# A change to a kernel

A Trainium2 kernel in raw Bass. Each change is traced through the code before it is run; then its result is given, and at the end why.

## The inputs

From the reference program:

~~~python
D_MODEL = 1024
BATCH = 1
SEQ = 1024
DEPTH = 2
DEC_BATCH = 8
DEC_SEQ = 8
PAST_LEN = 2048
PAGE_SIZE = 128
CONV_DIM = D_MODEL // 4
CONV_GROUPS = 4
CONV_W = 3
HG_WIDTH = D_MODEL // 4
HG_HEADS = 4
HG_DK = HG_WIDTH // HG_HEADS
HG_DV = HG_WIDTH // HG_HEADS
HG_CHUNK = 64
ATT_WIDTH = D_MODEL // 2
HEAD_DIM = 64
N_HEADS = ATT_WIDTH // HEAD_DIM
N_KV = 4
KV_WIDTH = N_KV * HEAD_DIM
IDX_HEADS = 8
IDX_DIM = 32
TOPK_MAX = 256
Q_BLOCK = 128
MIX_WIDTH = CONV_DIM + HG_WIDTH + ATT_WIDTH
N_MEM = 256
X_HEADS = 4
X_HEAD_DIM = 128
X_WIDTH = X_HEADS * X_HEAD_DIM
D_FF = 4 * D_MODEL
ROPE_THETA = 10000.0
LN_EPS = 1e-5
DN_ALPHA = (2 * DEPTH) ** 0.25
DN_BETA = (8 * DEPTH) ** -0.25
SPLIT_SIZES = (CONV_DIM, CONV_DIM, CONV_DIM, HG_WIDTH, HG_WIDTH, HG_WIDTH, HG_WIDTH,
               ATT_WIDTH, KV_WIDTH, KV_WIDTH, IDX_HEADS * IDX_DIM, IDX_DIM, IDX_HEADS)
SPLIT_POINTS = tuple(int(s) for s in np.cumsum(SPLIT_SIZES)[:-1])
N_IN = sum(SPLIT_SIZES)
F32 = jnp.float32
~~~

The reference program's inputs, by name, type and shape:

~~~text
x_prompt: float32 [1, 1024, 1024]
x_sample: float32 [8, 8, 1024]
cache_k: float32 [2, 160, 128, 4, 64]
cache_v: float32 [2, 160, 128, 4, 64]
cache_kidx: float32 [2, 160, 128, 32]
state_hgrn: float32 [2, 8, 4, 64, 64]
state_conv: float32 [2, 8, 2, 256]
cache_mem_k: float32 [2, 8, 256, 4, 128]
cache_mem_v: float32 [2, 8, 256, 4, 128]
page_table: int32 [8, 16]
mem_prompt: float32 [1, 256, 1024]
w_in: float32 [2, 1024, 3112]
w_conv: float32 [2, 3, 256]
hg_lb_logits: float32 [2, 256]
hg_norm: float32 [2, 256]
w_out: float32 [2, 1024, 1024]
ln1_g: float32 [2, 1024]
ln1_b: float32 [2, 1024]
w_xq: float32 [2, 1024, 512]
w_xk: float32 [2, 1024, 512]
w_xv: float32 [2, 1024, 512]
w_xo: float32 [2, 512, 1024]
ln2_g: float32 [2, 1024]
ln2_b: float32 [2, 1024]
w_up: float32 [2, 1024, 4096]
w_down: float32 [2, 4096, 1024]
ln3_g: float32 [2, 1024]
ln3_b: float32 [2, 1024]
~~~

## The kernel

This version passes the check below. Parts that the changes do not touch are left out, as marked.

~~~python
from contextlib import ExitStack, contextmanager
import concourse.bass as bass
from concourse import mybir
F32 = mybir.dt.float32
F32R = mybir.dt.float32r
BF16 = mybir.dt.bfloat16
U8 = mybir.dt.uint8
I32 = mybir.dt.int32
ALU = mybir.AluOpType
ACT = mybir.ActivationFunctionType
AX = mybir.AxisListType.X
P = 128
D = 1024
DEPTH = 2
SEQ = 1024
DB, DT = 8, 8
NS = DB * DT
TOK = SEQ + NS
NT = SEQ // P + 1
# ... lines 20 to 24 left out
HD, NKV, NH = 64, 4, 8
# ... lines 26 to 34 left out
EPS = 1e-5
# ... lines 36 to 39 left out
LEVELS = [64, 32, 16, 8, 4, 2, 1]
# ... lines 41 to 61 left out
        self.eng, self.sem, self.n = eng, sem, 0
    def mark(self, ins):
        self.n += 1
        ins.then_inc(self.sem, 1)
    def wait(self):
        self.eng.wait_ge(self.sem, self.n)
# ... lines 68 to 70 left out
def rows(t):
    return P if t < NT - 1 else NS
def build(nc, i, o):
    ctx = ExitStack()
    with ctx:
# ... lines 76 to 84 left out
        kvrow = ctx.enter_context(nc.sbuf_tensor("kv_rows", [P, DB * NPG], I32))
        ps = ctx.enter_context(nc.psum_tensor("ps", [P, 8 * 512], F32))
        sems, stacks, rest = [], [ctx], {}
        s_kit = ctx.enter_context(nc.semaphore("cached_kidx"))
        s_kvp = [ctx.enter_context(nc.semaphore(f"kv_gathered{n}")) for n in range(3)]
        def sem(name):
            s = stacks[-1].enter_context(nc.semaphore(name))
            sems.append(s)
            return s
        def at(region, off, *dims):
            n = 1
            for x in dims:
                n *= x
            base = (OFF[region] if isinstance(region, str) else region) + off
            if base < NHEAD:
                v = ar[:, base:base + n]
            else:
                v = rest["f32"][:, base - NHEAD:base - NHEAD + n]
            if len(dims) == 2:
                v = v.rearrange("p (a b) -> p a b", a=dims[0])
            if len(dims) == 3:
                v = v.rearrange("p (a b c) -> p a b c", a=dims[0], b=dims[1])
            if len(dims) == 4:
                v = v.rearrange("p (a b c d) -> p a b c d", a=dims[0], b=dims[1], c=dims[2])
            return v
        def cs(name):
            return cst[:, CST[name][0]:CST[name][1]]
        def bank(n, w=512):
            return ps[:, n * 512:n * 512 + w]
        def tcol(t):
            return slice(t * P, t * P + rows(t))
# ... lines 116 to 121 left out
        lb, oml = small[:, 4:6], small[:, 6:8]
        eps_t = small[:, 8:9]
# ... lines 124 to 151 left out
                dve.tensor_copy(cst16[:, :], at("A", 0, NCST16)).then_inc(s_cn, 1)
                dve.wait_ge(s_cn, 17)
                dve.tensor_copy(cst16[NS:P, 128 + TOK:], at("A", 0, NCST16)[0:NS, 128 + TOK:])
                dve.tensor_copy(msk[:, :], at("A", NCST16, NMASK))
# ... lines 156 to 216 left out
        with nc.Block() as block:
            @block.sync
            def _(sp):
                X = at("X", 0, NT, D)
# ... lines 221 to 232 left out
def topk(e, dve, ch):
    S, M = e["at"]("S", 0, SOFF + SW), e["at"]("M", 0, 2304 + SW)
# ... lines 235 to 266 left out
    def mark():
        count(ALU.is_gt)
        ch(dve.tensor_scalar(miss, cnt, -1.0, float(TOPK), ALU.mult, ALU.add))
        ch(dve.tensor_scalar(miss, miss, BIG, None, ALU.mult))
        for i, (off, w, moff) in enumerate(sel):
            x, u, t16 = S[:, off:off + w], M16[:, moff:moff + w], tie[:, 0:w]
            ch.mark(dve.tensor_scalar(u, x, thr[:, i:i + 1], BIG, ALU.is_lt, ALU.mult))
            ch(dve.tensor_scalar(t16, x, thr[:, i:i + 1], BIG, ALU.is_equal, ALU.mult))
            ch(dve.tensor_tensor_scan(x, t16, t16, 0.0, ALU.add, ALU.max))
            if i == n - 1:
                ch(dve.tensor_copy(other[NS:P, 0:1], x[0:NS, w - 1:w]))
                ch(dve.tensor_tensor(miss[NS:P, i:i + 1], miss[NS:P, i:i + 1], other[NS:P, 0:1], ALU.subtract))
            ch(dve.scalar_tensor_tensor(t16, x, miss[:, i:i + 1], t16, ALU.is_gt, ALU.mult))
            ch(dve.tensor_tensor(u, u, t16, ALU.max))
    return find, mark
def for_pages(eng, e, first, load, until=None):
# ... lines 283 to 306 left out
def index_block(e):
    nc, i, o, at, bank, tcol, sem, layer = (e[k] for k in ("nc", "i", "o", "at", "bank", "tcol", "sem", "layer"))
    ident, w_idx, ps = e["ident"], e["w_idx"], e["ps"]
    X = at("X", 0, NT, D)
# ... lines 311 to 313 left out
    QKI = at("C", 0, 3, TOK)
# ... lines 315 to 324 left out
    S = at("S", 0, SOFF + SW)
# ... lines 326 to 341 left out
    with nc.Block() as block:
# ... lines 343 to 361 left out
        def _(pe):
# ... lines 363 to 427 left out
            def sample_score(n):
# ... lines 429 to 434 left out
                for rr_ in range(2):
                    part = slice(64 * rr_, 64 * rr_ + 64)
# ... lines 437 to 510 left out
        def _(dve):
# ... lines 512 to 517 left out
            ch(dve.tensor_copy(e["lb"], e["lb_tab"][:, bass.ds(layer, 1), :].rearrange("p l c -> p (l c)")))
            ch(dve.tensor_scalar(e["oml"], e["lb"], -1.0, 1.0, ALU.mult, ALU.add))
# ... lines 520 to 522 left out
            def add(n):
# ... lines 524 to 575 left out
            for pb in range(4):
                for hq in range(4):
                    dst = QB[32 * pb:32 * pb + 32].rearrange("p g (i x y q) -> p g i x y q", i=2, x=2, y=4)
                    src = QKI[32 * hq:32 * hq + 32, 0:2, SEQ:TOK].rearrange("p x (g b q) -> p g x b q", g=2, b=4)
# ... lines 580 to 588 left out
HG_GROUPS = [(0, 3), (3, 6), (6, 9)]
def second(x, m):
    if not m:
        return x
    if len(x.shape) == 2:
        return x.rearrange("p (n a m) -> p n a m", a=2, m=m)[:, :, 1, :]
    return x.rearrange("p c (n a m) -> p c n a m", a=2, m=m)[:, :, :, 1, :]
def mixer_block(e):
    nc, i, o, at, bank, tcol, sem, layer = (e[k] for k in ("nc", "i", "o", "at", "bank", "tcol", "sem", "layer"))
    ident, par, ps = e["ident"], e["par"], e["ps"]
# ... lines 599 to 604 left out
    CH, CB, CC, GQ = (at("C", n * 2 * TOK, 2, TOK) for n in range(4))
    GF, GG = CH, CC
    nU = 2 * (SEQ + 2)
    UP = at("U", 0, 2, SEQ + 2)
    US = at("U", nU, 2, DB, DT + 2)
    GI = at("G", 0, NT, 256)
    w0 = par[:, 0:6].rearrange("p (j c) -> p j c", j=3)
    hgn = par[:, 6:8]
    cst0 = par[:, 8:8 + 4 * DB].rearrange("p (c b j) -> p c b j", c=2, b=DB)
    s_wl = e["s_wl"]
    s_fp, s_fe, s_up, s_ue, s_rp, s_re, s_rot = (sem(n) for n in (
        "feat_done", "feat_copied", "tok_done", "tok_copied", "rot_turned", "rot_copied", "rotated"))
    s_krd = [sem(f"k_rows_out{n}") for n in range(2)]
# ... lines 618 to 643 stand in the diff
        for gg, (ta, tb) in enumerate(HG_GROUPS):
            for nn in range(8):
                for t in range(ta, tb):
# ... lines 647 to 652 stand in the diff
            for n, (c0, w) in enumerate(WBLK):
                if n >= 2:
                    if n == 2:
                        sp.wait_ge(s_fp, 4)
                    if n == 3:
                        sp.wait_ge(s_fp, 8)
                    if n == 4:
                        sp.wait_ge(s_up, NT)
                    if n == 5:
                        sp.wait_ge(s_up, 2 * NT)
# ... lines 663 to 676 left out
            sp.wait_ge(s_cv, 1)
# ... lines 678 to 696 left out
        def _(pe):
# ... lines 698 to 714 left out
            def turn(n, t, chunks):
# ... lines 716 to 747 left out
            na = 0
            def heads_att(t, lhs, rhs, c0, m):
                nonlocal na
                R = rows(t)
                if na >= 2:
                    pe.wait_ge(s_ad, na - 1)
# ... lines 754 to 797 stand in the diff
                    for h in range(4):
                        c, hh = h // 2, h % 2
                        ins = pe.matmul(bank(7)[64 * hh:64 * hh + 64, c * HD:(c + 1) * HD],
                                        KHT[:, t % 2, h * HD:(h + 1) * HD], GI[:, t, h * HD:(h + 1) * HD],
# ... lines 802 to 824 stand in the diff
                        if n:
# ... lines 826 to 844 stand in the diff
            dst = [CH, CB, CC, GQ, GF, GG]
            nf = [0]
            def feat():
                f = nf[0]
                nf[0] += 1
                act.wait_ge(s_fp, f + 1)
                if f == 8:
                    act.wait_ge(s_cu, 1)
                act.copy(dst[f // 2][:, f % 2, :], ps[:, (f % 2) * 1536:(f % 2) * 1536 + TOK]).then_inc(s_fe, 1)
            def turned(n, t, chunks):
                act.wait_ge(s_rp, n + 1)
                src = bank(n % 2, chunks * P).rearrange("p (c s) -> p c s", c=chunks)[:, :, 0:rows(t)]
                if chunks == 2:
                    act.copy(kT[:, :, tcol(t)], src).then_inc(s_re, 1)
                else:
                    act.mul(qT[:, :, tcol(t)], src, -(HD ** -0.5)).then_inc(s_re, 1)
            for _ in range(8):
                feat()
            for n in range(2):
                for t in range(NT):
                    u, R = NT * n + t, rows(t)
                    act.wait_ge(s_up, u + 1)
                    if u >= 2:
                        act.wait_ge(s_rot, u - 1)
                    if n == 0:
                        act.copy(V[0:R, t, :], bank(6 + u % 2)[0:R, 256:512])
                        act.copy(zk[0:R, u % 2, 0:256], bank(6 + u % 2)[0:R, 0:256]).then_inc(s_ue, 1)
                    else:
                        act.copy(zk[0:R, u % 2, :], bank(6 + u % 2)[0:R, :]).then_inc(s_ue, 1)
                    if t >= 2:
                        turned(NT * n + t - 2, t - 2, 2 + 2 * n)
                for t in (NT - 2, NT - 1):
                    turned(NT * n + t, t, 2 + 2 * n)
# ... lines 878 to 880 left out
            act.activation(GF, GF, ACT.Sigmoid).then_inc(s_sg, 1)
            for t in range(NT):
                u, R = 2 * NT + t, rows(t)
                act.wait_ge(s_up, u + 1)
# ... lines 885 to 928 stand in the diff
            ch = chains(e, pool, "pool")
            ch.mark(pool.memset(UP[:, :, 0:2], 0.0))
# ... lines 931 to 933 left out
            for c in range(2):
                ch.mark(pool.tensor_tensor(UP[:, c, 2:], CH[:, c, 0:SEQ], CC[:, c, 0:SEQ], ALU.mult))
                ins = pool.tensor_tensor(US[:, c, :, 2:], CH[:, c, SEQ:TOK].rearrange("p (b s) -> p b s", b=DB),
                                         CC[:, c, SEQ:TOK].rearrange("p (b s) -> p b s", b=DB), ALU.mult)
                ch(ins)
            pool.engine_nop().then_inc(s_cu, 1)
            def rotate(n, t, w):
# ... lines 941 to 961 left out
                else:
# ... lines 963 to 975 left out
                    pool.engine_nop().then_inc(s_rot, 1)
# ... lines 977 to 980 left out
            for c in range(2):
                for part in range(3):
                    a = 512 * part
                    if part < 2:
                        dst, src, n = CB[:, c, a:a + 512], lambda j: UP[:, c, a + j:a + j + 512], 512
                    else:
                        dst, src, n = (CB[:, c, SEQ:TOK].rearrange("p (b s) -> p b s", b=DB),
# ... lines 988 to 991 left out
                    ch(pool.tensor_scalar(a0, src(0), w0[:, 0, c:c + 1], None, ALU.mult))
                    ch(pool.tensor_scalar(a1, src(1), w0[:, 1, c:c + 1], None, ALU.mult))
                    ch(pool.tensor_tensor(a0, a0, a1, ALU.add))
                    ch(pool.tensor_scalar(a1, src(2), w0[:, 2, c:c + 1], None, ALU.mult))
                    ch(pool.tensor_tensor(a0, a0, a1, ALU.add))
                    ch(pool.tensor_tensor(dst, dst, a0, ALU.mult))
            pool.engine_nop().then_inc(s_cv, 1)
# ... lines 999 to 1063 stand in the diff
            ch = chains(e, dve, "dve")
            find, mark = topk(e, dve, ch)
            ch.mark(dve.tensor_scalar(e["krow"], e["krow"], float(NPHYS * ID), None, ALU.add))
            find()
            mark()
            ch.mark(dve.tensor_scalar(M16[:, 0:P], e["causal"], -1.0, None, ALU.mult))
# ... lines 1070 to 1082 stand in the diff
                    ch.mark(dve.tensor_tensor(KH[:, c, v].rearrange("p (n m) -> p n m", m=m),
# ... lines 1084 to 1154 stand in the diff
    ident, ident16 = e["ident"], e["ident16"]
    qT, kT, V = at("X", 0, 4, TOK), at("X", 4 * TOK, 2, TOK), at("X", 6 * TOK, NT, 256)
    YT = at("A", 0, KC, TOK)
    M16 = at("M", 0, 2304 + SW).bitcast(BF16)
    KV = [[at(*x, NPG // 2, 512) for x in half] for half in (
        (("W", 0), ("W", 4096)), (("C", 0), ("C", 4096)), (("X", 0), ("S", 0)))]
    Pb, PT = at("S", 0, 3, 2, SEQ), at("G", 0, 4, 512)
# ... lines 1162 to 1169 left out
    for n, (t, c) in enumerate(units):
        W = (t + 1) * P
# ... lines 1172 to 1182 left out
    s_kp = e["s_kvp"]
# ... lines 1184 to 1195 left out
    with nc.Block() as block:
# ... lines 1197 to 1214 left out
        def _(pe):
            def scores(ci):
# ... lines 1217 to 1220 left out
                for hh in range(2):
                    part = slice(64 * hh, 64 * hh + 64)
# ... lines 1223 to 1225 left out
            def turn(q):
# ... lines 1227 to 1233 left out
            def values(q):
                n, tiles = groups[q]
                t, c = units[n]
                pe.wait_ge(s_ga, q + 1)
                if c == 0 and t >= 2 and q == groups_of[n][0]:
                    pe.wait_ge(s_ye, t - 1)
                for k, (j, hh) in enumerate(tiles):
                    kv = 2 * (c // 2) + hh
                    ins = pe.matmul(bank(6 + t % 2)[64 * hh:64 * hh + 64, c * P:(c + 1) * P],
                                    V[:, j, kv * HD:(kv + 1) * HD], PT[:, q % 4, k * P:(k + 1) * P],
                                    start=(j == 0), stop=(j == t), skip_group_check=True)
                ins.then_inc(s_pv, 1)
# ... lines 1246 to 1337 left out
        def _(act):
            def exp(n, hh):
                t, c = units[n]
                W = (t + 1) * P
# ... lines 1342 to 1472 left out
        sem = e["sem"]
        self.in_, self.var, self.root, self.unit, self.ready = (
            sem(name + x) for x in ("_params", "_var", "_root", "_unit", "_ready"))
        self.st = e["stat"][:, 40:64].rearrange("p (a b) -> p a b", a=2)
# ... lines 1477 to 1482 left out
        R, k = rows(t), t % 2
# ... lines 1484 to 1491 left out
        R, k = rows(t), t % 2
# ... lines 1493 to 1497 left out
        R, k = rows(t), t % 2
# ... lines 1499 to 1507 left out
        R = rows(t)
# ... lines 1509 to 1514 left out
def out_block(e):
    nc, i, o, at, bank, tcol, sem, layer = (e[k] for k in ("nc", "i", "o", "at", "bank", "tcol", "sem", "layer"))
    ident, ps = e["ident"], e["ps"]
    X, YT = at("X", 0, NT, D), at("A", 0, KC, TOK)
# ... lines 1519 to 1527 left out
    s_op, s_oa, s_ht, s_he = (sem(n) for n in ("out_done", "out_added", "h_turned", "h_copied"))
# ... lines 1529 to 1637 left out
def cross_block(e):
    nc, i, o, at, bank, tcol, sem, layer = (e[k] for k in ("nc", "i", "o", "at", "bank", "tcol", "sem", "layer"))
    ident, ps = e["ident"], e["ps"]
    X, HT = at("X", 0, NT, D), at("A", 0, KC, TOK)
# ... lines 1642 to 1654 left out
    s_sk, s_sv = [sem(f"mem_keys{n}") for n in range(4)], [sem(f"mem_values{n}") for n in range(4)]
    s_qp, s_qe, s_qm = (sem(n) for n in ("xq_done", "xq_copied", "xq_masked"))
    s_sp, s_sb, s_mx, s_ex, s_pn, s_tp, s_te, s_pv, s_pe, s_xp, s_xa, s_ht, s_he, s_vb = (sem(n) for n in (
        "xs_done", "xs_batch", "xs_max", "xs_exp", "xp_scaled", "xp_turned", "xp_copied", "xo_done", "xo_copied",
        "xproj_done", "xproj_added", "h2_turned", "h2_copied", "xv_batch"))
# ... lines 1660 to 1729 left out
            def values(t):
                pe.wait_ge(s_te, t + 1)
                if t:
                    pe.wait_ge(s_pe, t)
                if t < NT - 1:
                    for h in range(XH):
                        for a in range(2):
                            ins = pe.matmul(bank(4)[:, h * P:(h + 1) * P], MV[:, a, h * P:(h + 1) * P],
                                            PT[:, 2 * h + a, :], start=(a == 0), stop=(a == 1))
                    ins.then_inc(s_pv, 1)
                else:
                    for b in range(DB):
                        pe.wait_ge(s_sv[b % 4], 16 * (b // 4 + 1))
                        for h in range(XH):
                            for a in range(2):
                                ins = pe.matmul(bank(4)[:, h * P + b * DT:h * P + (b + 1) * DT],
                                                SV[b % 4][:, a, h * P:(h + 1) * P],
                                                PT[:, 2 * h + a, b * DT:(b + 1) * DT], start=(a == 0), stop=(a == 1))
                        ins.then_inc(s_vb, 1)
# ... lines 1749 to 1871 left out
    nc, i, o, at, bank, tcol, sem, layer = (e[k] for k in ("nc", "i", "o", "at", "bank", "tcol", "sem", "layer"))
    ps = e["ps"]
# ... lines 1874 to 1887 left out
    s_ub, s_rl, s_sq, s_qh, s_ql, s_dn, s_ad = (sem(n) for n in (
        "up_halves", "up_relu", "u_squared", "u_high", "u_low", "down_done", "down_added"))
# ... lines 1890 to 2131 left out
    ins = {k: nc.dram_tensor("in_" + k, v.shape, mybir.dt.from_np(v.dtype), kind="ExternalInput").ap()
           for k, v in arrays.items()}
# ... lines 2134 to 2144 left out
~~~

## The check

Each version is built for the chip and then run in the instruction-level simulator with its race detector on. The run must end, and the outputs must be finite and agree with the reference within bounds. A version can fail by a data race, a semaphore race, a deadlock, NaN or inf, wrong values, a read of memory that it has not written, or a refusal by the build. The simulator fills memory that was never written with NaN and refuses most reads of bytes that still belong to an earlier tile.

## Change 1, to the kernel above

~~~diff
--- before.py
+++ after.py
@@ -618,26 +618,31 @@
     s_qs, s_kd, s_tk = sem("hg_qk_scaled"), sem("hg_end_diff"), sem("topk_tiles_done")
     s_cu, s_cv, s_co = (sem(n) for n in ("conv_u", "conv_done", "mix_out"))
     s_hin, s_oa = sem("hg_state_in"), sem("hg_sample_att_o")
-    s_sg, s_lf, s_kk, s_b, s_D, s_E, s_G = (sem(n) for n in (
-        "hg_sigmoid", "hg_logf", "hg_gate", "hg_cumsum", "hg_diff", "hg_exp", "hg_level"))
+    s_sg, s_lf, s_kk, s_b, s_E, s_G = (sem(n) for n in (
+        "hg_sigmoid", "hg_logf", "hg_gate", "hg_cumsum", "hg_exp", "hg_level"))
+    s_D = [sem(f"hg_diff{c}") for c in range(2)]
+    s_kx, s_e0, s_gg, s_nv, s_nl = (sem(n) for n in (
+        "hg_end_exp", "hg_start_exp", "hg_gate_out", "hg_mean_sq", "hg_mean_sq_log"))
     s_hz, s_ap, s_ad, s_kp, s_ke, s_pp, s_sv, s_op, s_oe = (sem(n) for n in (
         "hg_zeroed", "hg_att", "hg_att_kept", "hg_k_turned", "hg_k_copied", "hg_update", "hg_state", "hg_o", "hg_o_copied"))
     s_vb, s_n1, s_n2, s_n3, s_n4 = (sem(n) for n in ("hg_v_spread", "hg_sq", "hg_sum", "hg_rs", "hg_norm"))
-    BB = at("W", 0, 2, TOK)
+    BB = at("S", 2 * TOK, 2, TOK)
+    KH = at("W", 0, 2, TOK)
     QT = at("W", 2 * TOK, 2, TOK)
-    KH = at("W", 4 * TOK, 2, TOK)
-    S0 = at("W", 6 * TOK, DB, 2, HD)
-    VB = at("W", 6 * TOK + 1024, DB, HD)
+    S0 = at("W", 4 * TOK, DB, 2, HD)
+    VB = at("S", 2 * TOK, 4, DB, HD)
     E0 = at("A", 4 * TOK, 2, TOK)
-    GL = [at("A", 6 * TOK, 2, 384), at("S", 2 * TOK, 2, 384), at("A", 6 * TOK + 768, 2, 384)]
+    GL = [at("C", 0, 2, 384), at("S", 4 * TOK, 2, 384), at("C", 768, 2, 384)]
+    VT = [at("C", 1536, 2, P), at("C", 1792, 2, P)]
     KK = at("S", 0, 2, TOK)
     YT = at("A", 0, KC, TOK)
-    att = at("U", 0, 4, 512)
-    slot = lambda t: t % 3 if t < NT - 1 else 3
-    KHT = at("S", 2 * TOK + 768, 2, 256)
+    KHT = at("W", 7552, 2, 256)
     lvl = lambda n: e["msk"][:, n * P:(n + 1) * P]
+    def att(t):
+        k = t % 6 if t < NT - 1 else 6
+        return at("U", 512 * k, 512) if k < 4 else at("W", 6016 + 512 * (k - 4), 512)
     def st(n):
-        return (at("U", 2048, 2, 64), at("W", 6 * TOK + 1536, 2, 64))[n % 2]
+        return (at("U", 2048, 2, 64), at("W", 5888, 2, 64))[n % 2]
     zk, rk, tr = at("G", 0, 2, 512), at("G", 1024, 2, 512), at("S", SOFF + SW, 2, 512)
     def products_until(g, n):
         c = 0
@@ -647,6 +652,33 @@
                     c += not (t == NT - 1 and nn and LEVELS[nn - 1] >= DT)
                 if (gg, nn) == (g, n):
                     return c
+    def level_view(L, x, c0):
+        g, n = (L - 1) // 7, (L - 1) % 7 + 1
+        ta, tb = HG_GROUPS[g]
+        m = LEVELS[n - 1]
+        ww = min(tb * P, TOK) - ta * P if m < DT or g < 2 else 2 * P
+        return [x[:, c, c0:c0 + ww].rearrange("p (n a m) -> p n a m", a=2, m=m) for c in range(2)]
+    def diff(eng, ch, L, c):
+        g, n = (L - 1) // 7, (L - 1) % 7 + 1
+        m = LEVELS[n - 1]
+        if L > 3:
+            eng.wait_ge(s_ap, products_until((L - 4) // 7, (L - 4) % 7 + 1))
+        out, b = level_view(L, GL[L % 3], 0)[c], level_view(L, BB, HG_GROUPS[g][0] * P)[c]
+        nb = b.shape[1]
+        ref = b[:, :, 0, m - 1:m].broadcast_to([P, nb, m])
+        ch.mark(eng.tensor_tensor(out[:, :, 0, :], ref, b[:, :, 0, :], ALU.subtract))
+        ch.mark(eng.tensor_tensor(out[:, :, 1, :], b[:, :, 1, :], ref, ALU.subtract))
+        ch.wait()
+        eng.engine_nop().then_inc(s_D[c], 1)
+    slots = [(g, n) for g in range(3) for n in range(8)]
+    work = {k: [] for k in range(len(slots) + 6)}
+    for g, (ta, tb) in enumerate(HG_GROUPS):
+        first, stride = (8 * g + 9, 2) if g < 2 else (8 * g + 8, 1)
+        for k, t in enumerate(range(ta, tb)):
+            for job, d in (("turn", 0), ("out", 1), ("norm", 2), ("unit", 3 if g == 2 else 4)):
+                work[first + stride * k + d].append((job, t))
+    todo = lambda k, *kinds: [t for job in kinds for what, t in work[k] if what == job]
+    nlev = lambda k: 7 * slots[k][0] + slots[k][1] if k < len(slots) and slots[k][1] else None
     with nc.Block() as block:
         @block.sync
         def _(sp):
@@ -754,44 +786,59 @@
                 cols = slice(t * P - c0, t * P - c0 + R)
                 for h in range(4):
                     c, hh = h // 2, h % 2
-                    part = slice(64 * hh, 64 * hh + 64)
-                    ins = pe.matmul(second(bank(2 * (na % 2) + hh)[0:R, c * P:c * P + R], m), lhs[part, c, cols],
+                    part, a = slice(64 * hh, 64 * hh + 64), 1024 * (na % 2) + 512 * hh + 256 * c
+                    ins = pe.matmul(second(ps[0:R, a:a + R], m), lhs[part, c, cols],
                                     second(rhs[part, c, cols], m), start=True, stop=True)
                 ins.then_inc(s_ap, 1)
                 na += 1
-            def tile_out(t):
+            def turn_k(t):
                 R = rows(t)
-                if t >= 1:
+                if t == 0:
+                    pe.wait_ge(s_qs, 1)
+                else:
                     pe.wait_ge(s_ke, t)
+                if squared:
+                    pe.wait_ge(s_nv, squared)
+                    pe.wait_ge(s_nl, squared)
                 for c in range(2):
                     ins = pe.transpose(bank(4)[0:R, c * P:(c + 1) * P], KH[:, c, tcol(t)], ident)
                 ins.then_inc(s_kp, 1)
-                if t:
+            def tile_out(t):
+                R = rows(t)
+                pe.wait_ge(s_ad, products_until(t // 3, 7))
+                if t == 0:
+                    pe.wait_ge(s_hin, 16)
+                else:
                     pe.wait_ge(s_sv, t)
                     pe.wait_ge(s_oe, t)
+                def values(c, hh):
+                    h, part = 2 * c + hh, slice(64 * hh, 64 * hh + 64)
+                    return pe.matmul(bank(5 + hh)[part, c * P:c * P + R], GI[0:R, t, h * HD:(h + 1) * HD],
+                                     att(t)[0:R, hh * 256 + c * P:hh * 256 + c * P + R],
+                                     start=True, stop=False, skip_group_check=True)
                 for c in range(2):
-                    for hh in range(2):
-                        h, part = 2 * c + hh, slice(64 * hh, 64 * hh + 64)
-                        out = bank(5 + hh)[part, c * P:c * P + R]
-                        if hh == 0 and c and t == NT - 1:
-                            pe.wait_ge(s_oa, 2)
-                        ins = pe.matmul(out, GI[0:R, t, h * HD:(h + 1) * HD],
-                                        att[0:R, slot(t), hh * 256 + c * P:hh * 256 + c * P + R],
-                                        start=True, stop=False, skip_group_check=True)
-                        if t < NT - 1:
-                            ins = pe.matmul(out, st(t)[part, c, :], QT[part, c, tcol(t)], start=False, stop=True,
-                                            skip_group_check=True)
-                    if t == NT - 1:
-                        ins.then_inc(s_oa, 1)
-                        pe.wait_ge(s_oa, 2 * c + 1)
+                    if t < NT - 1:
+                        for hh in range(2):
+                            values(c, hh)
                         for hh in range(2):
                             part = slice(64 * hh, 64 * hh + 64)
-                            for b in range(DB):
-                                ins = pe.matmul(bank(5 + hh)[part, c * P + b * DT:c * P + (b + 1) * DT],
-                                                S0[part, b, c, :], QT[part, c, SEQ + b * DT:SEQ + (b + 1) * DT],
-                                                start=False, stop=(b == DB - 1), skip_group_check=True)
-                        if c == 0:
-                            ins.then_inc(s_oa, 1)
+                            ins = pe.matmul(bank(5 + hh)[part, c * P:c * P + R], st(t)[part, c, :],
+                                            QT[part, c, tcol(t)], start=False, stop=True, skip_group_check=True)
+                        continue
+                    if c:
+                        pe.wait_ge(s_oa, 2)
+                    for hh in range(2):
+                        ins = values(c, hh)
+                    ins.then_inc(s_oa, 1)
+                    pe.wait_ge(s_oa, 2 * c + 1)
+                    for hh in range(2):
+                        part = slice(64 * hh, 64 * hh + 64)
+                        for b in range(DB):
+                            ins = pe.matmul(bank(5 + hh)[part, c * P + b * DT:c * P + (b + 1) * DT],
+                                            S0[part, b, c, :], QT[part, c, SEQ + b * DT:SEQ + (b + 1) * DT],
+                                            start=False, stop=(b == DB - 1), skip_group_check=True)
+                    if c == 0:
+                        ins.then_inc(s_oa, 1)
                 ins.then_inc(s_op, 1)
                 pe.wait_ge(s_ke, t + 1)
                 if t < NT - 1:
@@ -802,23 +849,32 @@
                                         start=True, stop=True)
                     ins.then_inc(s_pp, 1)
                 else:
+                    pe.wait_ge(s_vb, 4)
                     for c in range(2):
                         for hh in range(2):
                             h = 2 * c + hh
-                            pe.wait_ge(s_vb, h + 1)
-                            ins = pe.matmul(bank((7, 4)[c])[64 * hh:64 * hh + 64, :],
+                            ins = pe.matmul(bank((7, 0)[c])[64 * hh:64 * hh + 64, :],
                                             KHT[0:NS, t % 2, h * HD:(h + 1) * HD],
-                                            VB[0:NS].rearrange("p b v -> p (b v)"), start=True, stop=True)
-                            ins.then_inc(s_pp, 1)
-            for g, (ta, tb) in enumerate(HG_GROUPS):
-                for n in range(8):
+                                            VB[0:NS, h].rearrange("p b v -> p (b v)"), start=True, stop=True)
+                    ins.then_inc(s_pp, 1)
+            def mean_square(t):
+                R = rows(t)
+                pe.wait_ge(s_n1, t + 1)
+                pe.wait_ge(s_ke, turned)
+                if t:
+                    pe.wait_ge(s_nv, t)
+                    pe.wait_ge(s_nl, t)
+                pe.matmul(bank(4)[:, 256:512].rearrange("p (c s) -> p c s", c=2)[:, :, 0:R], e["cs"]("heads"),
+                          QT[:, :, tcol(t)], start=True, stop=True).then_inc(s_n2, 1)
+            turned = squared = 0
+            pe.wait_ge(s_kk, 1)
+            for k in range(len(work)):
+                if k < len(slots):
+                    g, n = slots[k]
+                    ta, tb = HG_GROUPS[g]
                     m = LEVELS[n - 1] if n else 0
                     if n:
                         pe.wait_ge(s_G, 7 * g + n)
-                    else:
-                        pe.wait_ge(s_kk, 1)
-                        if g == 0:
-                            pe.wait_ge(s_hz, 1)
                     for t in range(ta, tb):
                         if t == NT - 1 and m >= DT:
                             continue
@@ -826,19 +882,16 @@
                             heads_att(t, GL[(7 * g + n) % 3], GL[(7 * g + n) % 3], ta * P, m)
                         else:
                             heads_att(t, KK, GQ, 0, 0)
-                pe.wait_ge(s_ad, na)
-                if g == 0:
-                    pe.wait_ge(s_qs, 1)
-                    pe.wait_ge(s_hin, 16)
-                for t in range(ta, tb):
+                if k == len(slots):
+                    pe.wait_ge(s_ad, na)
+                for t in todo(k, "turn"):
+                    turn_k(t)
+                    turned = t + 1
+                for t in todo(k, "out"):
                     tile_out(t)
-            pe.wait_ge(s_n1, 1)
-            pe.wait_ge(s_sv, NT)
-            for n in range(2):
-                for a, b in ((0, 512), (512, 1024), (1024, TOK)):
-                    ins = pe.matmul(ps[:, n * 1536 + a:n * 1536 + b], e["cs"]("heads"), QT[:, n, a:b],
-                                    start=True, stop=True)
-            ins.then_inc(s_n2, 1)
+                for t in todo(k, "norm"):
+                    mean_square(t)
+                    squared = t + 1
         @block.scalar
         def _(act):
             ch = chains(e, act, "act")
@@ -885,44 +938,60 @@
                 act.copy(GI[0:R, t, :], bank(6 + u % 2, 256)[0:R, :]).then_inc(s_ue, 1)
             act.wait_ge(s_kk, 1)
             act.activation(GF, GF, ACT.Ln).then_inc(s_lf, 1)
+            act.preload_act_table_set("natural_log_exp_and_others")
+            def level(L):
+                g, n = (L - 1) // 7, (L - 1) % 7 + 1
+                ta, tb = HG_GROUPS[g]
+                ww = min(tb * P, TOK) - ta * P if LEVELS[n - 1] < DT or g < 2 else 2 * P
+                x = GL[L % 3][:, :, 0:ww]
+                act.wait_ge(s_D[0], L)
+                act.wait_ge(s_D[1], L)
+                act.activation(x, x, ACT.Exp).then_inc(s_E, 1)
             feat()
+            level(1)
             feat()
-            act.wait_ge(s_b, 1)
-            act.activation(E0, BB, ACT.Exp).then_inc(s_E, 1)
             act.wait_ge(s_kd, 1)
-            act.activation(KH, KH, ACT.Exp).then_inc(s_E, 1)
-            for g, (ta, tb) in enumerate(HG_GROUPS):
-                w = min(tb * P, TOK) - ta * P
-                for n in range(1, 8):
-                    ww = w if LEVELS[n - 1] < DT or g < 2 else 2 * P
-                    x = GL[(7 * g + n) % 3][:, :, 0:ww]
-                    act.wait_ge(s_D, 7 * g + n)
-                    act.activation(x, x, ACT.Exp).then_inc(s_E, 1)
-                if g == 2:
+            act.activation(KH, KH, ACT.Exp).then_inc(s_kx, 1)
+            act.wait_ge(s_fp, 12)
+            act.activation(E0, BB, ACT.Exp).then_inc(s_e0, 1)
+            def k_turned(t):
+                R = rows(t)
+                act.wait_ge(s_kp, t + 1)
+                if t >= 2:
+                    act.wait_ge(s_pp, t - 1)
+                act.copy(KHT[0:R, t % 2, :], bank(4, 256)[0:R, :]).then_inc(s_ke, 1)
+            def o_copied(t):
+                R = rows(t)
+                act.wait_ge(s_op, t + 1)
+                for hh in range(2):
+                    part = slice(64 * hh, 64 * hh + 64)
+                    src = bank(5 + hh, 256)[part].rearrange("p (c s) -> p c s", c=2)[:, :, 0:R]
+                    ins = act.activation(QT[part, :, tcol(t)], src, ACT.Square)
+                    if hh:
+                        ins.then_inc(s_n1, 1)
+                    ins = act.copy(YT[part, 2:4, tcol(t)], src)
+                ins.then_inc(s_oe, 1)
+            def root(t):
+                x = KH[:, :, tcol(t)]
+                act.wait_ge(s_n2, t + 1)
+                ins = act.activation(x, bank(4)[:, 256:512].rearrange("p (c s) -> p c s", c=2)[:, :, 0:rows(t)], ACT.Ln,
+                                     bias=e["eps_t"], scale=1.0 / HD)
+                ins.then_inc(s_nl, 1)
+                act.wait_ge(s_nl, t + 1)
+                act.activation(x, x, ACT.Exp, scale=-0.5).then_inc(s_n3, 1)
+            for k in range(len(work)):
+                if k + 1 < len(slots) and slots[k + 1][1] and k:
+                    level(nlev(k + 1))
+                for t in todo(k, "turn"):
+                    k_turned(t)
+                for t in todo(k, "out"):
+                    o_copied(t)
+                for t in todo(k, "norm"):
+                    root(t)
+                if k == 7:
                     act.wait_ge(s_fe, 12)
                     act.activation(GG, GG, ACT.Sigmoid).then_inc(s_sg, 1)
-                for t in range(ta, tb):
-                    R = rows(t)
-                    act.wait_ge(s_kp, t + 1)
-                    if t >= 2:
-                        act.wait_ge(s_pp, t - 1)
-                    act.copy(KHT[0:R, t % 2, :], bank(4, 256)[0:R, :]).then_inc(s_ke, 1)
-                    act.wait_ge(s_op, t + 1)
-                    for hh in range(2):
-                        part = slice(64 * hh, 64 * hh + 64)
-                        ins = act.copy(YT[part, 2:4, tcol(t)],
-                                       bank(5 + hh, 256)[part].rearrange("p (c s) -> p c s", c=2)[:, :, 0:R])
-                    ins.then_inc(s_oe, 1)
-            act.wait_ge(s_oe, NT)
-            act.activation(QT, YT[:, 2:4, :], ACT.Square).then_inc(s_n1, 1)
-            act.wait_ge(s_n2, 1)
-            for n in range(2):
-                ins = act.activation(E0[:, n, :], ps[:, n * 1536:n * 1536 + TOK], ACT.Identity,
-                                     bias=e["eps_t"], scale=1.0 / HD)
-                ch.mark(ins)
-            ch.wait()
-            ch(act.activation(KH, E0, ACT.Ln))
-            act.activation(KH, KH, ACT.Exp, scale=-0.5).then_inc(s_n3, 1)
+                    act.preload_act_table_set("natural_log_exp_and_others")
             keep(e, ch, "act")
         @block.gpsimd
         def _(pool):
@@ -999,65 +1068,46 @@
             pool.wait_ge(s_co, 64)
             ch(pool.memset(st(0), 0.0))
             pool.memset(at("U", 0, 2048), 0.0).then_inc(s_hz, 1)
-            pool.wait_ge(s_sg, 1)
-            pool.wait_ge(s_tk, 1)
-            ch(pool.tensor_scalar(KK, GF, -1.0, 1.0, ALU.mult, ALU.add))
-            for c in range(2):
-                ch.mark(pool.tensor_scalar(KK[:, c, :], KK[:, c, :], e["oml"][:, c:c + 1], None, ALU.mult))
-                ch.mark(pool.tensor_scalar(GF[:, c, :], GF[:, c, :], e["oml"][:, c:c + 1], e["lb"][:, c:c + 1],
-                                           ALU.mult, ALU.add))
-            ch.wait()
-            pool.engine_nop().then_inc(s_kk, 1)
+            def mult(L):
+                g, n = (L - 1) // 7, (L - 1) % 7 + 1
+                out, kk, q = (level_view(L, x, c0) for x, c0 in (
+                    (GL[L % 3], 0), (KK, HG_GROUPS[g][0] * P), (GQ, HG_GROUPS[g][0] * P)))
+                pool.wait_ge(s_E, L)
+                for c in range(2):
+                    ch.mark(pool.tensor_tensor(out[c][:, :, 0, :], out[c][:, :, 0, :], kk[c][:, :, 0, :], ALU.mult))
+                    ch.mark(pool.tensor_tensor(out[c][:, :, 1, :], out[c][:, :, 1, :], q[c][:, :, 1, :], ALU.mult))
+                ch.wait()
+                pool.engine_nop().then_inc(s_G, 1)
             pool.wait_ge(s_b, 1)
-            for g, (ta, tb) in enumerate(HG_GROUPS):
-                w = min(tb * P, TOK) - ta * P
-                def views(n, x, c0):
-                    m = LEVELS[n - 1]
-                    ww = w if m < DT or g < 2 else 2 * P
-                    return [x[:, c, c0:c0 + ww].rearrange("p (n a m) -> p n a m", a=2, m=m) for c in range(2)]
-                def diff(n):
-                    m = LEVELS[n - 1]
-                    L = 7 * g + n
-                    if L == 2:
-                        pool.wait_ge(s_fp, 12)
-                        pool.wait_ge(s_up, 3 * NT)
-                    if L > 3:
-                        pool.wait_ge(s_ap, products_until((L - 4) // 7, (L - 4) % 7 + 1))
-                    out, b = views(n, GL[L % 3], 0), views(n, BB, ta * P)
+            diff(pool, ch, 1, 1)
+            diff(pool, ch, 2, 1)
+            mult(1)
+            pool.wait_ge(s_fp, 12)
+            pool.wait_ge(s_up, 3 * NT)
+            pool.memset(at("W", 6016, 1536), 0.0).then_inc(s_hz, 1)
+            for k in range(len(work)):
+                L = nlev(k)
+                if L and L + 2 <= 21:
+                    diff(pool, ch, L + 2, 1)
+                if L and L + 1 <= 21:
+                    mult(L + 1)
+                if k == len(slots) - 1:
+                    pool.wait_ge(s_D[0], 21)
+                    pool.wait_ge(s_D[1], 21)
+                    for h in range(4):
+                        pool.tensor_tensor(VB[0:NS, h],
+                                           GI[0:NS, NT - 1, h * HD:(h + 1) * HD].unsqueeze(1).broadcast_to([NS, DB, HD]),
+                                           e["cs"]("batch")[0:NS].unsqueeze(2).broadcast_to([NS, DB, HD]), ALU.mult
+                                           ).then_inc(s_vb, 1)
+                if k == 8:
+                    pool.wait_ge(s_sg, 2)
                     for c in range(2):
-                        nb = b[c].shape[1]
-                        ref = b[c][:, :, 0, m - 1:m].broadcast_to([P, nb, m])
-                        ch.mark(pool.tensor_tensor(out[c][:, :, 0, :], ref, b[c][:, :, 0, :], ALU.subtract))
-                        ch.mark(pool.tensor_tensor(out[c][:, :, 1, :], b[c][:, :, 1, :], ref, ALU.subtract))
+                        ch.mark(pool.tensor_scalar(GG[:, c, :], GG[:, c, :], hgn[:, c:c + 1], None, ALU.mult))
                     ch.wait()
-                    pool.engine_nop().then_inc(s_D, 1)
-                def mult(n):
-                    out, k, q = views(n, GL[(7 * g + n) % 3], 0), views(n, KK, ta * P), views(n, GQ, ta * P)
-                    for c in range(2):
-                        ch.mark(pool.tensor_tensor(out[c][:, :, 0, :], out[c][:, :, 0, :], k[c][:, :, 0, :], ALU.mult))
-                        ch.mark(pool.tensor_tensor(out[c][:, :, 1, :], out[c][:, :, 1, :], q[c][:, :, 1, :], ALU.mult))
-                    ch.wait()
-                    pool.engine_nop().then_inc(s_G, 1)
-                for n in range(8):
-                    if n < 7:
-                        diff(n + 1)
-                    if n:
-                        pool.wait_ge(s_E, 2 + 7 * g + n)
-                        mult(n)
-            for h in range(4):
-                if h == 0:
-                    pool.wait_ge(s_hin, 16)
-                else:
-                    pool.wait_ge(s_pp, NT - 1 + h)
-                pool.tensor_tensor(VB[0:NS], GI[0:NS, NT - 1, h * HD:(h + 1) * HD].unsqueeze(1).broadcast_to([NS, DB, HD]),
-                                   e["cs"]("batch")[0:NS].unsqueeze(2).broadcast_to([NS, DB, HD]), ALU.mult
-                                   ).then_inc(s_vb, 1)
-            pool.wait_ge(s_sg, 2)
-            for c in range(2):
-                ch.mark(pool.tensor_scalar(GG[:, c, :], GG[:, c, :], hgn[:, c:c + 1], None, ALU.mult))
-            ch.wait()
-            pool.wait_ge(s_n1, 1)
-            pool.tensor_tensor(YT[:, 2:4, :], YT[:, 2:4, :], GG, ALU.mult).then_inc(s_n4, 1)
+                for t in todo(k, "norm"):
+                    x = YT[:, 2:4, tcol(t)]
+                    pool.wait_ge(s_oe, t + 1)
+                    pool.tensor_tensor(x, x, GG[:, :, tcol(t)], ALU.mult).then_inc(s_n4, 1)
             keep(e, ch, "pool")
         @block.vector
         def _(dve):
@@ -1070,13 +1120,23 @@
             ch.mark(dve.memset(M16[:, P:2 * P], 0.0))
             ch(dve.tensor_scalar(M16[:, 2 * P:3 * P], e["causal"], -1.0, None, ALU.mult))
             dve.engine_nop().then_inc(s_tk, 1)
+            dve.wait_ge(s_sg, 1)
+            ch(dve.tensor_scalar(KK, GF, -1.0, 1.0, ALU.mult, ALU.add))
+            for c in range(2):
+                ch.mark(dve.tensor_scalar(KK[:, c, :], KK[:, c, :], e["oml"][:, c:c + 1], None, ALU.mult))
+                ch.mark(dve.tensor_scalar(GF[:, c, :], GF[:, c, :], e["oml"][:, c:c + 1], e["lb"][:, c:c + 1],
+                                          ALU.mult, ALU.add))
+            ch.wait()
+            dve.engine_nop().then_inc(s_kk, 1)
             dve.wait_ge(s_lf, 1)
-            dve.wait_ge(s_up, 3 * NT)
             for c in range(2):
                 ins = dve.tensor_tensor_scan(BB[:, c, :], e["start16"], GF[:, c, :], 0.0, ALU.mult, ALU.add)
-            ins.then_inc(s_b, 1)
-            dve.wait_ge(s_b, 1)
-            dve.wait_ge(s_fp, 12)
+                ch.mark(ins)
+            ch.wait()
+            dve.engine_nop().then_inc(s_b, 1)
+            diff(dve, ch, 1, 0)
+            diff(dve, ch, 2, 0)
+            dve.wait_ge(s_up, 3 * NT)
             for c in range(2):
                 for v, n, m in ((slice(0, SEQ), NT - 1, P), (slice(SEQ, TOK), DB, DT)):
                     bv = BB[:, c, v].rearrange("p (n m) -> p n m", m=m)
@@ -1084,71 +1144,90 @@
                                               bv[:, :, m - 1:m].broadcast_to([P, n, m]), bv, ALU.subtract))
             ch.wait()
             dve.engine_nop().then_inc(s_kd, 1)
-            dve.wait_ge(s_cv, 1)
-            ch.mark(dve.tensor_copy(YT[:, 0:2, :], CB))
             na = 0
-            dve.wait_ge(s_hz, 1)
-            for g, (ta, tb) in enumerate(HG_GROUPS):
-                for n in range(8):
-                    m = LEVELS[n - 1] if n else 0
-                    for t in range(ta, tb):
-                        if t == NT - 1 and m >= DT:
-                            continue
-                        R = rows(t)
-                        dve.wait_ge(s_ap, na + 1)
-                        if g and n == 0:
-                            dve.wait_ge(s_op, t - 2)
-                        src = ps[:, 1024 * (na % 2):1024 * (na % 2) + 1024].rearrange("p (b s) -> p b s", b=2)
-                        out = att[:, slot(t), :].rearrange("p (b s) -> p b s", b=2)
-                        q = second(lvl(n)[0:R, 0:R], m)
-                        for b in range(2):
-                            ins = dve.copy_predicated(
-                                second(out[0:R, b, :].rearrange("p (c s) -> p c s", c=2)[:, :, 0:R], m),
-                                q.unsqueeze(1).broadcast_to([R, 2, *q.shape[1:]]),
-                                second(src[0:R, b, 0:256].rearrange("p (c s) -> p c s", c=2)[:, :, 0:R], m))
-                        ins.then_inc(s_ad, 1)
-                        na += 1
-                    if g == 0 and n == 2:
-                        dve.wait_ge(s_E, 2)
-                        ch.mark(dve.tensor_tensor(QT, GQ, E0, ALU.mult))
-                        ch(dve.tensor_tensor(KH, KK, KH, ALU.mult))
-                        dve.engine_nop().then_inc(s_qs, 1)
-                for t in range(ta, tb):
-                    if t < NT - 1:
-                        dve.wait_ge(s_pp, t + 1)
-                        if t == 0:
-                            dve.wait_ge(s_E, 1)
-                        if t >= 1:
-                            dve.wait_ge(s_op, t)
-                            dve.wait_ge(s_sv, t)
-                        for c in range(2):
-                            ins = dve.scalar_tensor_tensor(st(t + 1)[:, c, :], st(t)[:, c, :],
-                                                           E0[:, c, t * P + P - 1:t * P + P],
-                                                           bank(7)[:, c * HD:(c + 1) * HD], ALU.mult, ALU.add)
-                            if c == 0:
-                                ch.mark(ins)
-                        ins.then_inc(s_sv, 1)
-                    else:
-                        dve.wait_ge(s_op, NT)
-                        for c in range(2):
-                            x = S0[:, :, c, :]
-                            last = E0[:, c, SEQ:TOK].rearrange("p (b s) -> p b s", b=DB)[:, :, DT - 1:DT]
-                            ch(dve.tensor_tensor(x, x, last.broadcast_to([P, DB, HD]), ALU.mult))
-                        dve.wait_ge(s_pp, NT - 1 + 4)
-                        for c in range(2):
-                            x = S0[:, :, c, :]
-                            ins = dve.tensor_tensor(x, x, bank((7, 4)[c]).rearrange("p (b s) -> p b s", b=DB), ALU.add)
-                            if c == 0:
-                                ch.mark(ins)
-                        ins.then_inc(s_sv, 1)
-            dve.wait_ge(s_n3, 1)
+            def keep_att(t, n):
+                nonlocal na
+                R, m = rows(t), LEVELS[n - 1] if n else 0
+                dve.wait_ge(s_ap, na + 1)
+                if n == 0:
+                    if t == 0:
+                        dve.wait_ge(s_hz, 1)
+                    if t == 4:
+                        dve.wait_ge(s_hz, 2)
+                    if 6 <= t < NT - 1:
+                        dve.wait_ge(s_op, t - 5)
+                src = ps[0:R, 1024 * (na % 2):1024 * (na % 2) + 1024].rearrange("p (i s) -> p i s", i=4)[:, :, 0:R]
+                out = att(t)[0:R].rearrange("p (i s) -> p i s", i=4)[:, :, 0:R]
+                q = lvl(n)[0:R, 0:R].unsqueeze(1).broadcast_to([R, 4, R])
+                dve.copy_predicated(second(out, m), second(q, m), second(src, m)).then_inc(s_ad, 1)
+                na += 1
+            def state(t):
+                if t < NT - 1:
+                    dve.wait_ge(s_pp, t + 1)
+                    if t == 0:
+                        dve.wait_ge(s_e0, 1)
+                    if t >= 1:
+                        dve.wait_ge(s_op, t)
+                        dve.wait_ge(s_sv, t)
+                    for c in range(2):
+                        ins = dve.scalar_tensor_tensor(st(t + 1)[:, c, :], st(t)[:, c, :],
+                                                       E0[:, c, t * P + P - 1:t * P + P],
+                                                       bank(7)[:, c * HD:(c + 1) * HD], ALU.mult, ALU.add)
+                        if c == 0:
+                            ch.mark(ins)
+                    ins.then_inc(s_sv, 1)
+                    return
+                dve.wait_ge(s_op, NT)
+                for c in range(2):
+                    x = S0[:, :, c, :]
+                    last = E0[:, c, SEQ:TOK].rearrange("p (b s) -> p b s", b=DB)[:, :, DT - 1:DT]
+                    ch(dve.tensor_tensor(x, x, last.broadcast_to([P, DB, HD]), ALU.mult))
+                dve.wait_ge(s_pp, NT)
+                for c in range(2):
+                    x = S0[:, :, c, :]
+                    ins = dve.tensor_tensor(x, x, bank((7, 0)[c]).rearrange("p (b s) -> p b s", b=DB), ALU.add)
+                    if c == 0:
+                        ch.mark(ins)
+                ins.then_inc(s_sv, 1)
+            def unit(t):
+                x, r, v = QT[:, :, tcol(t)], KH[:, :, tcol(t)], VT[t % 2][:, :, 0:rows(t)]
+                dve.wait_ge(s_n3, t + 1)
+                dve.wait_ge(s_nv, t + 1)
+                ch(dve.tensor_tensor(x, r, v, ALU.mult))
+                ch(dve.scalar_tensor_tensor(x, x, -0.5, r, ALU.mult, ALU.mult))
+                ch(dve.scalar_tensor_tensor(x, x, 1.5, r, ALU.add, ALU.mult))
+                dve.wait_ge(s_n4, t + 1)
+                y = YT[:, 2:4, tcol(t)]
+                ch.mark(dve.tensor_tensor(y, y, x, ALU.mult))
+            for k in range(len(work)):
+                L = nlev(k)
+                if L and L + 2 <= 21:
+                    diff(dve, ch, L + 2, 0)
+                if k < len(slots):
+                    g, n = slots[k]
+                    for t in range(*HG_GROUPS[g]):
+                        if t < NT - 1 or n == 0 or LEVELS[n - 1] < DT:
+                            keep_att(t, n)
+                if k == 1:
+                    dve.wait_ge(s_kx, 1)
+                    ch(dve.tensor_tensor(KH, KK, KH, ALU.mult))
+                if k == 2:
+                    dve.wait_ge(s_e0, 1)
+                    ch(dve.tensor_tensor(QT, GQ, E0, ALU.mult))
+                    dve.engine_nop().then_inc(s_qs, 1)
+                if k == 3:
+                    dve.wait_ge(s_cv, 1)
+                    ch.mark(dve.tensor_copy(YT[:, 0:2, :], CB))
+                for t in todo(k, "out"):
+                    state(t)
+                for t in todo(k, "norm"):
+                    dve.wait_ge(s_n2, t + 1)
+                    dve.tensor_scalar(VT[t % 2][:, :, 0:rows(t)],
+                                      bank(4)[:, 256:512].rearrange("p (c s) -> p c s", c=2)[:, :, 0:rows(t)],
+                                      1.0 / HD, EPS, ALU.mult, ALU.add).then_inc(s_nv, 1)
+                for t in todo(k, "unit"):
+                    unit(t)
             ch.wait()
-            for c in range(2):
-                ch(dve.tensor_tensor(QT[:, c, :], KH[:, c, :], E0[:, c, :], ALU.mult))
-                ch(dve.scalar_tensor_tensor(QT[:, c, :], QT[:, c, :], -0.5, KH[:, c, :], ALU.mult, ALU.mult))
-                ch(dve.scalar_tensor_tensor(QT[:, c, :], QT[:, c, :], 1.5, KH[:, c, :], ALU.add, ALU.mult))
-            dve.wait_ge(s_n4, 1)
-            ch(dve.tensor_tensor(YT[:, 2:4, :], YT[:, 2:4, :], QT, ALU.mult))
             keep(e, ch, "dve")
 def attend_block(e):
     nc, i, o, at, bank, tcol, sem, layer = (e[k] for k in ("nc", "i", "o", "at", "bank", "tcol", "sem", "layer"))
~~~

### Trace

1. The hunks, in order (TOK = 1088, NT = 9).
- Declarations: `s_D` becomes two semaphores; `s_kx, s_e0, s_gg, s_nv, s_nl` are new. `BB` and `VB` move to S+2176, `KH` to W+0, `S0` to W+4352, `KHT` to W+7552, `st(1)` to W+5888. `GL` is C+0, S+4352, C+768; `VT` is C+1536/1792; `att(t)` has seven slots.
- Helpers: shared `diff`, and the schedule `work`.
- PE: products at `1024*(na%2)+512*hh+256*c`; new `turn_k`; reordered `tile_out`; sample update in banks 7 and 0; `mean_square` into bank 4, columns 256:512.
- PE loop over k; the `s_hz` wait and the final whole-width matmuls go.
- ACT: `level`, `k_turned`, `o_copied`, `root`, table preloads.
- Pool: diff for c=1, `mult`, a second memset on `s_hz`, `VB`, gating.
- DVE: takes over `KK`/`GF`, diff for c=0, `keep_att`, `state`, `unit`, the `VT` write.

2. Schedule. Turn/out/norm/unit slots: t0 9/10/11/13, t1 11/12/13/15, t2 13/14/15/17, t3 17/18/19/21, t4 19/20/21/23, t5 21/22/23/25, t6 24/25/26/27, t7 25/26/27/28, t8 26/27/28/29. `work` has 30 keys, so 29 is in range.

3. Layout. In W: `KH` 0–2176, `QT` –4352, `S0` –5376, `st(1)` 5888–6016, `att` 6016–7552, `KHT` –8064, all disjoint; the old layout reached 8192. `VB` (2048) fits in `BB` (2176). `GL[1]` ends at S+5120; `SOFF + SW`, where `tr` starts, is left out.

4. Are aliased bytes overwritten early? `GL[0]`, `GL[2]` and `VT` lie over `GF = CH`. DVE's `diff(dve, ch, 2, 0)` follows `ch.wait()` on the scans that read `GF`, and Pool waits `s_b` ≥ 1. Pool's conv reads of `CH` precede `s_cu`, which ACT waits for at f=8, ahead of `s_lf`. `VB` is written after `s_D[0]`, `s_D[1]` ≥ 21, the last diffs from `BB`. Closed.

5. Removed waits around W. `KH` is written after `dve.wait_ge(s_up, 3 * NT)`, the wait that guarded W+0 when `BB` lived there. `QT` is written after `s_e0`, which ACT raises behind `act.wait_ge(s_fp, 12)`. The memset of W+6016 waits on both `s_fp` 12 and `s_up` 27. The load of `S0` and its waits are left out, as is the guard between the last `feat` copies and the first `heads_att`.

6. Product indices. PE writes head (hh, c) at column 512·hh + 256·c; DVE views 1024 columns as i=4 blocks of 256, so i = 2·hh + c. `att(t)` as four blocks of 128 puts it at 256·hh + 128·c, which is what `values` reads. The two row halves go to different banks. `att(6)` reuses slot 0 after `s_op` ≥ 1, `att(7)` slot 1 after `s_op` ≥ 2; `att(4)`, `att(5)`, `att(8)` are zeroed before `s_hz` ≥ 2 at t=4. Indices agree.

7. Level pipeline, for a cycle. ACT: `level(1)` up front, k=1 gives level 2, k=7 none, k=8 level 8, k=22 level 21. Pool: `mult(1)` up front, k=1 diff 3 and mult 2, k=7 diff 9 and mult 8, k=9 diff 10 and mult 9. DVE at k=2 runs diff 4 with `s_ap` ≥ 6; product na=5 needs `s_ad` ≥ 4, and DVE kept six tiles by k=1. Mult 8 needs `s_E` ≥ 8, which needs only diff 8 from k=6. Each of `s_D[c]`, `s_E`, `s_G` totals 21. Could `s_hz` ≥ 1 be met by the second memset? That one is issued after Pool's waits on later marked Pool work; the first memset itself is unmarked, and the Trainium skill does not say that Pool completions keep order. A small doubt stays.

8. Tail. PE k=25: turn 7 (`s_ke` ≥ 7, `s_nv`/`s_nl` ≥ 6), out 6. k=26: turn 8, out 7 (`s_sv`, `s_oe` ≥ 7, then `s_ke` ≥ 8), `mean_square(6)` (`s_n1` ≥ 7, `s_ke` ≥ 9). ACT k=26: `k_turned(8)` needs `s_pp` ≥ 7, given by out 6. Out 8 raises `s_pp` once, to 9, matching `dve.wait_ge(s_pp, NT)`. Bank 0 is free after `pe.wait_ge(s_ad, na)` at k=24. No cycle shows.

9. Accumulation in banks 5 and 6. Per c and bank: one `start=True`, then the state matmul, before the next c starts. The c=0 group is finished when c=1 clears the bits, so the sums stand.

10. Norm buffers. `Square` overwrites `QT` at tile t after `s_op` ≥ t+1; `root` overwrites `KH` at tile t after its transpose (`s_kp` ≥ t+1, waited for earlier). `VT[0]`: written k=11, read k=13, rewritten k=15; at the end read k=27, rewritten k=28. `unit` waits `s_n3`, `s_nv`, `s_n4`. These hold.

11. Bank 4, PE against readers. `mean_square` waits `s_ke` ≥ `turned`, so ACT's copy of columns 0:256 is done. `turn_k` and the next `mean_square` wait `s_nv` and `s_nl`. The writer is kept apart from both readers.

12. Bank 4, reader against reader, first at k=11, t=0. PE raises `s_n2` to 1. ACT `root(0)`: `act.wait_ge(s_n2, t + 1)`, then `Ln` reads `bank(4)[:, 256:512]`. DVE: `dve.wait_ge(s_n2, t + 1)`, then `tensor_scalar` reads `bank(4)[:, 256:512]`. Does anything order the two? ACT never waits on `s_nv`; DVE never waits on `s_nl`, and its `s_n3` ≥ 1 wait comes in `unit(0)` at k=13. Indirectly: before its read DVE waits `s_ap` for level-10 products, which PE issued ahead of `mean_square(0)`. Before `root(0)` ACT waits `s_D` ≥ 11 (DVE's k=10) and `s_kp` ≥ 2. Neither chain passes through the other read. The Trainium skill, "PSUM — Partial Sum Buffer", states that ScalarE and VectorE on one bank and quadrant at once collide, reads against reads included. Both reads cover all 128 partitions and are released by one increment. The old code had ACT alone read the mean square and pass it through `E0` in SBUF. This is an unordered bank conflict, repeated for all nine tiles.

13. Operands. Pool touches SBUF only. `copy_predicated` and the `VT` write take one PSUM input each. The `mean_square` output stays inside one bank. The definition of `preload_act_table_set` is not shown.

14. Weighing. Steps 2 to 11 show no fault before k=11, apart from the small `s_hz` doubt and the omitted guards. The missing order of step 12 exists on every schedule. The forecast is a PSUM bank conflict on bank 4 between ACT's `root(0)` and DVE's `VT` write; a pass needs the detector to let two reads share a bank.

Verdict before the run: it fails with a data race (chance of passing: 22 in 100).

### Result

The version failed with a data race.

~~~text
PsumBankConflict: PSUM bank conflict (core 0): Activation READ(ps) and the earlier DVE READ(ps) both use PSUM bank 4, partitions 0-31, and nothing orders them: the earlier instruction is DVE instruction #730 and engine Activation is only synchronized with DVE instructions through #727.
Prior Instruction I-4294 : DVE TensorScalarPtr wait:S[hg_sum]>=1 out=[dt.float32@arena_rest_set+19456:[[31140, 128], [1, 256]]] in=[dt.float32@ps_set+2304:[[4096, 128], [1, 256]], 0.015625, 0.00001] op0=AluOpType.mult reverse0=False op1=AluOpType.add reverse1=False apply_transpose=False is_tensor_scalar_addr=False is_scalar_tensor_tensor=False is_tensor_tensor_scan=False negate_second_output=False  update:S[hg_mean_sq]++1
Current Instruction I-2814 : ACT Activation wait:S[hg_sum]>=1 out=[dt.float32@arena_rest_set:[[31140, 128], [1088, 2], [1, 128]]] in=[dt.float32@ps_set+2304:[[4096, 128], [1, 256]], dt.float32@small_set+8:[[192, 128], [1, 1]], 0.015625, 0] func=ActivationFunctionType.Ln  update:S[hg_mean_sq_log]++1
~~~

## Trying a fix

Step 12 found it: DVE #730, the `VT` read raising `hg_mean_sq`, and ACT's `Ln`, raising `hg_mean_sq_log`, both wait only `hg_sum` >= 1 on bank 4; ACT knows DVE through #727. `root` must wait for the tile's `s_nv` before `Ln`.

~~~diff
--- before.py
+++ after.py
@@ -975,4 +975,5 @@
                 x = KH[:, :, tcol(t)]
                 act.wait_ge(s_n2, t + 1)
+                act.wait_ge(s_nv, t + 1)
                 ins = act.activation(x, bank(4)[:, 256:512].rearrange("p (c s) -> p c s", c=2)[:, :, 0:rows(t)], ACT.Ln,
                                      bias=e["eps_t"], scale=1.0 / HD)
~~~

The increment `s_nv` sits on DVE's PSUM read, so every `Ln` starts after it, for all nine tiles. DVE's norm step in slot k needs products and copies that ACT's earlier slots, or its earlier steps in slot k, release; `unit` comes later, so no cycle appears. The next `s_nv` increment follows PE's wait for the counted ones. The risk is a later fault that the early stop hid, such as an omitted guard, or wrong values. Chance of passing: 77 in 100.

The patched version passed the check.

The run confirms that one wait in `root` clears the conflict and that no deadlock or later fault follows in the simulator; the patched version was not run on a chip. The patch cures the fault: DVE's read of bank 4 completes before `Ln` starts. It gives up the overlap of those two reads, and it also makes `Ln` and the ACT work behind it wait until DVE has reached and finished its read. A `dve.wait_ge(s_nl, t + 1)` before the `VT` write, in place of the new wait, would order the reads the other way round (not run); with both waits each engine would wait for the other.

## Why change 1 failed

The rule that decides the case is in the Trainium skill, "PSUM — Partial Sum Buffer": two engines on one bank and quadrant at once collide, reads against reads included. In the earlier kernel ACT alone read the mean square and left it in `E0`, so no second reader needed ordering.

A chip would be harmed when the reads overlap: that page reports an error status and mostly wrong data for colliding readers (not run).

The trace in hindsight. Step 12 decided it: it named both readers of `bank(4)[:, 256:512]`, the shared `s_n2` wait and tile 0. Step 3 rested on the left-out `SOFF + SW`, step 5 on the left-out load of `S0` and the guard before the first `heads_att`. The patched version keeps those lines and both `s_hz` increments, so the checker accepts them; step 7's doubt about Pool completion order stays open for the chip. The doubt of step 14 is settled: the detector refuses two unordered reads of one bank and quadrant by two engines.

To carry over. When a change lets both ScalarE and VectorE read one PSUM bank and quadrant, check that a wait or a chain of waits orders the two reads, since such reads can collide even when both follow the writer and even at different columns.
